# A change to a kernel

A Trainium2 kernel in Tile. Each change is traced through the code before it is run; then its result is given, and at the end why.

## The inputs

From the reference program:

~~~python
D_MODEL = 1024
BATCH = 1
SEQ = 512
DEPTH = 2
N_A_LAYERS = DEPTH // 2
N_B_LAYERS = DEPTH - N_A_LAYERS
PLE_DIM = 256
SSM_DIM = D_MODEL
SSM_GROUP_DIM = 16
SSM_GROUPS = SSM_DIM // SSM_GROUP_DIM
SSM_STATE = 64
SSM_CHUNK = 128
N_HEADS = 8
HEAD_DIM = 64
Q_BLOCK = 128
REL_BUCKETS = 32
REL_MAX_EXACT = REL_BUCKETS // 2
REL_MAX_DIST = 128
D_FF = 2816
CONV_WIDTH = 3
NEG_INF = -1e30
EPS = 1e-6
kernel_name = "yoco_s5_diffattn_convffn_hybrid"
~~~

The reference program's inputs, by name, type and shape:

~~~text
x: float32 [1, 512, 1024]
p: float32 [2, 1, 512, 256]
ssm_norm: float32 [1, 1024]
ssm_w_in: float32 [1, 1024, 1024]
ssm_log_dt: float32 [1, 64]
ssm_lambda_re: float32 [1, 64, 64]
ssm_lambda_im: float32 [1, 64, 64]
ssm_b_re: float32 [1, 64, 64, 16]
ssm_b_im: float32 [1, 64, 64, 16]
ssm_c_re: float32 [1, 64, 16, 64]
ssm_c_im: float32 [1, 64, 16, 64]
ssm_d: float32 [1, 1024]
ssm_w_glu: float32 [1, 1024, 2048]
kv_norm: float32 [1024]
kv_w: float32 [1024, 2048]
k_norm: float32 [64]
attn_norm: float32 [1, 1024]
attn_w_q: float32 [1, 1024, 1024]
q_norm: float32 [1, 64]
lambda_q1: float32 [1, 64]
lambda_k1: float32 [1, 64]
lambda_q2: float32 [1, 64]
lambda_k2: float32 [1, 64]
subln: float32 [1, 128]
attn_w_o: float32 [1, 1024, 1024]
rel_bias: float32 [32, 8]
ffn_norm: float32 [2, 1024]
ffn_w_up: float32 [2, 1024, 5632]
ffn_conv_w: float32 [2, 3, 5632]
ffn_conv_b: float32 [2, 5632]
ffn_w_down: float32 [2, 2816, 1024]
ple_norm: float32 [2, 1024]
ple_w_gate: float32 [2, 1024, 1024]
ple_w_proj: float32 [2, 256, 1024]
~~~

## The kernel

This version passes the check below. Parts that the changes do not touch are left out, as marked.

~~~python
import math
from contextlib import ExitStack, nullcontext
import numpy as np
import concourse.bass as bass
import concourse.tile as tile
from concourse import mybir
from concourse.masks import make_identity
F32 = mybir.dt.float32
F32R = mybir.dt.float32r
BF16 = mybir.dt.bfloat16
AF = mybir.ActivationFunctionType
ALU = mybir.AluOpType
AX = mybir.AxisListType
PSUM = bass.MemoryType.PSUM
P = 128
D = 1024
T = 512
NT = T // P
KD = D // P
DFF = 2816
NF = DFF // P
PLE = 256
EPS = 1e-6
NH = 8
SSM_GROUPS = 64
HD = 64
REL = 32
NEG_INF = -1e30
BANKS = {"mm": 2, "sc": 2, "aux": 2, "tp": 2}
U1 = {0: (0, 1), 1: (2, 3, 4), 2: (5, 6, 7)}
LAM_INIT = 0.8 - 0.6 * math.exp(-0.3)
def two_pi_parts():
    a = math.floor(2 * math.pi * 2 ** 9) / 2 ** 9
    b = math.floor((2 * math.pi - a) * 2 ** 21) / 2 ** 21
    return a, b, 2 * math.pi - a - b
MAGIC = 1.5 * 2.0 ** 23
TWO_PI = two_pi_parts()
LN2 = (math.floor(math.log(2.0) * 2 ** 14) / 2 ** 14, math.log(2.0) - math.floor(math.log(2.0) * 2 ** 14) / 2 ** 14)
PI_LOW = float(np.nextafter(np.float32(math.pi), np.float32(0)))
TURN = float(np.nextafter(np.float32(2 * math.pi), np.float32(0)))
class Trunk:
    def __init__(self, ctx, tc, io):
        self.tc, self.nc, self.io = tc, tc.nc, io
        nc = self.nc
        pool = lambda name, **k: ctx.enter_context(tc.tile_pool(name=name, **k))
# ... lines 46 to 49 left out
        self.ident = self.cpool.tile([P, P], F32, name="ident")
        make_identity(nc, self.ident)
        self.flip = self.cpool.tile([P, P], F32, name="flip")
        self.junk = self.cpool.tile([P, D], BF16, name="junk")
        self.mhalf = self.cpool.tile([P, 16], F32, name="mhalf")
        nc.vector.memset(self.mhalf, -0.5)
        nc.scalar.activation(self.junk[:, :16], self.mhalf, AF.Sin)
        self.cw = self.cpool.tile([P, 2 * NF, 4], F32, name="cw")
        self.neglam = self.cpool.tile([P, 1], F32, name="neglam")
        self.qgain = self.cpool.tile([P, 1], F32, name="qgain")
        self.gains = self.cpool.tile([P, 4, KD], F32, name="gains")
        self.xall = self.cpool.tile([P, NT, D], F32, name="x")
        self.x = [self.xall[:, t, :] for t in range(NT)]
        self.hTh = self.cpool.tile([P, KD, T], F32R, name="hTh")
        self.hTl = self.cpool.tile([P, KD, T], F32R, name="hTl")
        self.nw = self.nb = 0
        self.later, self.turns, self.last = [], [], None
    def bank(self, name, tag=None):
        if tag is None:
            tag = ("mm", "sc")[self.nb % 2]
            self.nb += 1
        return self.psum.tile([P, 512], F32, tag=tag, name=name, bufs=BANKS[tag])
    def stage(self, src):
        st = self.wpool.tile([P, 1024], F32, tag="wst", name=f"wst{self.nw}", bufs=5)
        self.nw += 1
        self.nc.sync.dma_start(st, src)
        return st
    def weight(self, src, g=None):
        return self.split(self.stage(src), g)
    def split(self, st, g=None):
        nc = self.nc
        hi = self.wpool.tile([P, 1024], F32R, tag="whi", name=f"hi_{st.name}")
        lo = self.wpool.tile([P, 1024], F32R, tag="wlo", name=f"lo_{st.name}")
# ... lines 83 to 91 left out
        return hi, lo
    def weights(self, src, g=None):
        return [self.weight(src[k], None if g is None else g[:, 2 * k:2 * k + 2]) for k in range(KD // 2)]
    def mm3(self, out, lhs, rhs, start, stop):
        nc = self.nc
        (ah, al), (bh, bl) = lhs, rhs
        nc.tensor.matmul(out, ah, bh, start=start, stop=False)
        nc.tensor.matmul(out, ah, bl, start=False, stop=False)
        nc.tensor.matmul(out, al, bh, start=False, stop=stop)
    def norm(self, nm):
        nc = self.nc
        g = self.npool.tile([P, D], F32, tag="gain", name=f"g_{nm}")
        nc.sync.dma_start(g, self.io[nm].broadcast_to([P, D]))
        def step(t):
            rs = self.npool.tile([P, 1], F32, tag="rs", name=f"rs_{nm}{t}", bufs=4)
            nc.gpsimd.tensor_tensor(rs, self.mean_square(t, nm), self.mhalf[:, 0:1], ALU.pow)
            xn = self.npool.tile([P, D], F32, tag="xn", name=f"xn_{nm}{t}")
            with self.tc.issue_after(self.turned.ins):
                nc.vector.scalar_tensor_tensor(xn, self.x[t], rs[:, 0:1], g, ALU.mult, ALU.mult)
            self.turns.append(lambda: [self.turn(xn, t, c, nm) for c in range(2)])
        return step
    def flush_turns(self, n=NT):
        todo, self.turns = self.turns[:n], self.turns[n:]
        for f in todo:
            f()
    def mean_square(self, t, nm):
        nc = self.nc
        ss = self.npool.tile([P, 1], F32, tag="ss", name=f"ss_{nm}{t}", bufs=4)
        nc.scalar.activation(self.junk, self.x[t], AF.Square, accum_out=ss)
        ms = self.npool.tile([P, 1], F32, tag="ms", name=f"ms_{nm}{t}", bufs=4)
        nc.vector.tensor_scalar(ms, ss, 1.0 / D, EPS, ALU.mult, ALU.add)
        return ms
    def turn(self, x, t, c, nm, tag="tp"):
        ps = self.bank(f"tp_{nm}{t}_{c}", tag)
        for j in range(4):
            k = 4 * c + j
            self.nc.tensor.transpose(ps[:, j * P:(j + 1) * P], x[:, k * P:(k + 1) * P], self.ident)
        self.split_hT(ps, 4 * c, t)
    def split_hT(self, ps, k, t):
        oh = self.hTh[:, k:k + 4, t * P:(t + 1) * P]
        ol = self.hTl[:, k:k + 4, t * P:(t + 1) * P]
        src = ps.rearrange("p (k t) -> p k t", k=4)
        self.copied = self.nc.scalar.copy(oh, src)
        self.turned = self.nc.vector.tensor_tensor(ol, src, oh.bitcast(F32), ALU.subtract)
    def load_conv(self, i):
        self.nc.sync.dma_start(self.cw, self.io["conv"][i])
    def ffn(self, i, nxt, order=(0, 1), before=None, after=None):
        nc, tc, io = self.nc, self.tc, self.io
        with ExitStack() as ctx:
            fp = ctx.enter_context(tc.tile_pool(name=f"ffn{i}", bufs=2))
            inter = {}
            for a, b in ((0, 12), (12, NF)):
# ... lines 144 to 155 left out
                for f in fs:
# ... lines 157 to 161 left out
                    ps = self.up_banks(i, f)
                    self.up(ps, w, slice(0, T))
                    inter[f] = self.conv_gate(i, f, fp, ps)
                for nb in range(2):
                    last = b == NF and nb == 1
                    n = nxt() if last else None
                    w = [self.weight(io["w_down"][i, nb, k // 2]) for k in range(a, b, 2)]
                    wk = lambda k: [p.rearrange("p (k n) -> p k n", k=2)[:, k % 2, :] for p in w[(k - a) // 2]]
                    po = [self.bank(f"dn{i}_{a}_{nb}_{t}") for t in range(NT)]
                    mid = a + 6 if last else b
                    def down(k, t):
                        self.mm3(po[t], [z[:, t * P:(t + 1) * P] for z in inter[k]], wk(k), k == a, k == b - 1)
# ... lines 174 to 176 left out
                    for t in range(NT):
                        for k in range(mid, b):
                            down(k, t)
                        if last and t:
                            n(t - 1)
                        self.add_x(t, nb, po[t])
# ... lines 183 to 185 left out
    def up_weights(self, i, f):
        return [self.weight(self.io["w_up"][i, f, c]) for c in range(2)]
    def up_banks(self, i, f):
        return [self.bank(f"up{i}_{f}_{s}") for s in range(2)]
    def up(self, ps, w, c, parts=(0, 1)):
        for s in parts:
            for k in range(KD):
                wk = [z.rearrange("p (k s n) -> p k s n", k=4, s=2)[:, k % 4, s, :] for z in w[k // 4]]
                self.mm3(ps[s][:, c], wk, (self.hTh[:, k, c], self.hTl[:, k, c]), k == 0, k == KD - 1)
    def conv_gate(self, i, f, fp, ps):
        nc = self.nc
        acc = []
        for s in range(2):
            n = f + s * NF
            c = fp.tile([P, T], F32, tag=f"acc{s}", name=f"acc{i}_{f}_{s}")
            nc.scalar.activation(c, ps[s], AF.Identity, bias=self.cw[:, n, 3:4], scale=self.cw[:, n, 2:3])
            nc.vector.scalar_tensor_tensor(c[:, 1:], ps[s][:, :T - 1], self.cw[:, n, 1:2], c[:, 1:], ALU.mult, ALU.add)
            nc.vector.scalar_tensor_tensor(c[:, 2:], ps[s][:, :T - 2], self.cw[:, n, 0:1], c[:, 2:], ALU.mult, ALU.add)
            acc.append(c)
        nc.scalar.activation(acc[0], acc[0], AF.Gelu_apprx_tanh)
        nc.vector.tensor_tensor(acc[1], acc[0], acc[1], ALU.mult)
        ih = fp.tile([P, T], F32R, tag="ih", name=f"ih{i}_{f}", bufs=14)
        il = fp.tile([P, T], F32R, tag="il", name=f"il{i}_{f}", bufs=14)
        nc.scalar.copy(ih, acc[1])
        nc.vector.tensor_tensor(il, acc[1], ih.bitcast(F32), ALU.subtract)
        return ih, il
    def ple(self, i, me, nxt=None):
        nc, tc, io = self.nc, self.tc, self.io
        with ExitStack() as ctx:
            pp = ctx.enter_context(tc.tile_pool(name=f"ple{i}", bufs=2))
            pT = self.weight(io["pT"][i])
            pk = lambda k, t: [z.rearrange("p (k t) -> p k t", k=2)[:, k, t * P:(t + 1) * P] for z in pT]
            for nb in range(2):
                n = nxt() if nb and nxt else None
                wp = self.weight(io["w_proj"][i, nb, 0])
                wpk = lambda k: [z.rearrange("p (k n) -> p k n", k=2)[:, k, :] for z in wp]
                w = self.weights(io["w_gate"][i, nb], self.gains[:, 2 + i])
                pg = [self.bank(f"pg{i}_{nb}_{t}") for t in range(NT)]
                early = NT if nxt else NT - 1
                if nb:
                    for t in range(early):
                        self.project_k(pg[t], w, t, 0, KD // 2)
                for t in range(NT):
                    pr = self.bank(f"pr{i}_{nb}_{t}", "aux")
                    for k in range(2):
                        self.mm3(pr, pk(k, t), wpk(k), k == 0, k == 1)
                    s = pp.tile([P, 512], F32, tag="sg", name=f"sg{i}_{nb}_{t}")
                    cols = [slice(0, 512)] if not nb or t < early else [slice(0, 256), slice(256, 512)]
                    for c in cols:
                        if c.start:
                            pg[t] = self.bank(f"pg{i}_{nb}_{t}b", "tp")
                        self.project_k(pg[t], w, t, KD // 2 if nb and t < early else 0, KD, c)
                        if n and t:
                            n(t - 1)
                        nc.scalar.activation(s[:, c], pg[t][:, c], AF.Sigmoid, scale=me.rs[:, t:t + 1])
                        nc.vector.tensor_tensor(s[:, c], pr[:, c], s[:, c], ALU.mult)
                        x = self.x[t][:, nb * 512:(nb + 1) * 512][:, c]
                        nc.vector.tensor_tensor(x, s[:, c], x, ALU.add)
                        if not nxt:
                            nc.sync.dma_start(io["out"][t, :, nb * 512:(nb + 1) * 512][:, c], x)
            if n:
                n(NT - 1)
            return n
    def ssm_load(self, sp):
        nc, io = self.nc, self.io
        xk = io["x"].rearrange("t p d -> (t p) d").rearrange("(k j) d -> k j d", j=4)
        par = sp.tile([P, 158], F32, name="s5", bufs=1)
        self.arena = [self.npool.tile([P, D], F32, tag="gain", name=f"arena{n}") for n in range(2)]
        nc.sync.dma_start(par, io["s5"])
        st = []
        for j in range(4):
            nc.sync.dma_start(self.x[j][:, :512], xk[:, j, :512])
            if j < 2:
                st.append(self.stage(io["w_in"][0, j]))
        for j in range(4):
            nc.sync.dma_start(self.x[j][:, 512:], xk[:, j, 512:])
            if j < 2:
                st.append(self.stage(io["w_in"][0, 2 + j]))
        self.gssm, self.maskS, self.dskip = par[:, :8], par[:, 8:10], par[:, 10:42]
        self.lr, self.li, self.grid, self.log_dt = par[:, 42:74], par[:, 74:106], par[:, 106:126], par[:, 126:]
        return st
    def ssm_params(self, sp):
        nc, io = self.nc, self.io
        n = [0, 0]
        arena, arena2 = self.arena
        def tl(shape=None):
            if shape is None:
                n[1] += 1
                o = 32 * (n[1] - 1)
                if o >= D:
                    assert o < D + 224
                    return arena2[:, o - D:o - D + 32]
                return arena[:, o:o + 32]
            n[0] += 1
            return sp.tile(list(shape), F32, name=f"sp{n[0]}", bufs=1)
        V, A_, S_, M_ = nc.vector, ALU.add, ALU.subtract, ALU.mult
        def tt(a, b, op, o=None):
            o = tl() if o is None else o
            V.tensor_tensor(o, a, b, op)
            return o
        def ts(a, s1, op0, s2=None, op1=None, o=None):
            o = tl() if o is None else o
            if op1 is None:
                V.tensor_scalar(o, a, s1, None, op0)
            else:
                V.tensor_scalar(o, a, s1, s2, op0, op1)
            return o
        lr, li, grid = self.lr, self.li, self.grid
        halfpi = self.halfpi = sp.tile([P, 1], F32, name="halfpi", bufs=1)
        V.memset(halfpi, math.pi / 2)
        itile = sp.tile([P, 32], mybir.dt.int32, name="sp_int", bufs=1)
        dt = self.exp(self.log_dt, tl, itile)
        mag = self.exp(tt(lr, dt, M_), tl, itile)
        th = tt(li, dt, M_)
        t = tl()
        turns = ts(th, 1.0 / (2 * math.pi), M_, MAGIC, A_, t)
# ... lines 302 to 310 left out
        nc.scalar.activation(sn, r, AF.Sin)
        nc.scalar.activation(cs, ab, AF.Sin, bias=halfpi[:, 0:1], scale=-1.0)
        co = self.co = tl((P, 2, 8, 2, 4, 4))
        pw = lambda i, n=1: [co[:, r, :, 1, :, i - 1:i - 1 + n] for r in range(2)]
# ... lines 315 to 317 left out
        def cmul(a, b, o):
            sh = list(o[0].shape)
            a = [z.broadcast_to(sh) for z in a]
            u, v = (z[:, :, :, :sh[3]] for z in cm)
            for k, op in ((0, S_), (1, A_)):
                tt(a[0], b[k], M_, u)
                tt(a[1], b[1 - k], M_, v)
                tt(u, v, op, o[k])
# ... lines 326 to 331 left out
        self.mag4 = tt(m2, m2, M_, tl((P, 32)))
        den = tt(tt(lr, lr, M_), tt(li, li, M_), A_)
        rden = tl()
        V.reciprocal(rden, den)
        fs = lambda i, n: [co[:, r, :, 0, :, i:i + n] for r in range(2)]
        f = first(fs(0, 1))
        am1, ai = ts(a1[0], -1.0, A_, o=by_batch(tl())), a1[1]
        lrb, lib, rdb = (by_batch(z) for z in (lr, li, rden))
        mul = lambda x, y: tt(x, y, M_, by_batch(tl()))
        add = lambda x, y, op: tt(x, y, op, by_batch(tl()))
        tt(add(mul(am1, lrb), mul(ai, lib), A_), rdb, M_, f[0])
        tt(add(mul(ai, lrb), mul(am1, lib), S_), rdb, M_, f[1])
        cmul(fs(0, 1), pw(1, 3), fs(1, 3))
        ph = ts(r, 2.0 / math.pi, M_)
# ... lines 346 to 351 left out
        big = [P, 32, 20]
        g3 = grid.rearrange("p (o n) -> p o n", o=1).broadcast_to(big)
        bc = lambda z: z.rearrange("p (n o) -> p n o", o=1).broadcast_to(big)
        V.tensor_tensor(fr, g3, bc(hi), M_)
        rn = arena2[:, 256:896].rearrange("p (q n) -> p q n", q=32)
        V.tensor_scalar(rn, fr, MAGIC, MAGIC, A_, S_)
        V.tensor_tensor(fr, fr, rn, S_)
        V.tensor_tensor(rn, g3, bc(lo), M_)
        V.tensor_tensor(fr, fr, rn, A_)
        self.frac = fr
        self.toep = [sp.tile([P, 512], F32, name=f"toep{n}", bufs=1) for n in range(2)]
        for t in self.toep:
            nc.gpsimd.memset(t, 0.0)
        self.decay = [sp.tile([P, 512], F32, name=f"decay{n}", bufs=1) for n in range(2)]
        for t in self.decay:
            nc.gpsimd.memset(t.rearrange("p (q k) -> p q k", q=4)[:, :, 0:1], 0.0)
        self.magic = tl((P, 1))
        nc.gpsimd.memset(self.magic, MAGIC)
    def exp(self, x, tl, itile):
        V, A_, S_, M_ = self.nc.vector, ALU.add, ALU.subtract, ALU.mult
# ... lines 372 to 385 left out
    def ssm_tables(self, sp, b):
# ... lines 387 to 389 left out
        s = sp.tile([P, 256], F32, tag="ang", name=f"ang{b}", bufs=1)
        v = s.rearrange("p (q a b) -> p q a b", q=4, a=4)
        a = fr[:, :, :4].rearrange("p q (a o) -> p q a o", o=1).broadcast_to(sh)
        c = fr[:, :, 4:].rearrange("p q (o b) -> p q o b", o=1).broadcast_to(sh)
        nc.vector.tensor_tensor(v, a, c, ALU.add)
        r = sp.tile([P, 256], F32, tag="rnd", name=f"rnd{b}", bufs=1)
        nc.scalar.activation(r, s, AF.Identity, bias=self.magic[:, 0:1])
        nc.vector.scalar_tensor_tensor(s, r, MAGIC, s, ALU.subtract, ALU.subtract)
        tab = sp.tile([P, 3, 4, P], F32, tag="tab", name=f"tab{b}", bufs=2)
        dk = self.decay[b % 2]
        m4 = self.mag4[:, 4 * b:4 * b + 4].rearrange("p (q o) -> p q o", o=1).broadcast_to([P, 4, P - 1])
        nc.gpsimd.tensor_copy(dk.rearrange("p (q k) -> p q k", q=4)[:, :, 1:], m4)
        half = lambda z: z.rearrange("p (q k) -> p q k", q=4)
        for i, sgn in ((0, 1), (2, -1)):
            nc.scalar.activation(tab[:, i, :, 64:], half(s), AF.Sin, scale=-sgn * TURN)
            nc.scalar.activation(mirror(tab[:, i, :, :64]), half(s), AF.Sin, scale=sgn * TURN)
        nc.scalar.activation(r, s, AF.Abs)
        nc.scalar.activation(tab[:, 1, :, 64:], half(r), AF.Sin, bias=self.halfpi[:, 0:1], scale=-TURN)
        nc.scalar.activation(mirror(tab[:, 1, :, :64]), half(r), AF.Sin, bias=self.halfpi[:, 0:1], scale=-TURN)
        return tab, dk
    def cprod(self, sp, m, b):
        V = self.nc.vector
        sh = [P, 8, 4, 16]
        wo = sp.tile([P, 2, 2, 4, 4, 16], F32, tag="wo", name=f"wo{b}", bufs=1)
        o = wo.rearrange("p r s q n c -> p r (s q) n c")
        t = sp.tile(sh, F32, tag="wot", name=f"wot{b}", bufs=1)
        k = [self.co[:, r, b].rearrange("p s q (n o) -> p (s q) n o", o=1).broadcast_to(sh) for r in range(2)]
        mr = [m[:, r].rearrange("p s q (o c) -> p (s q) o c", o=1).broadcast_to(sh) for r in range(2)]
        V.tensor_tensor(o[:, 0], k[0], mr[0], ALU.mult)
        V.tensor_tensor(t, k[1], mr[1], ALU.mult)
        V.tensor_tensor(o[:, 0], o[:, 0], t, ALU.subtract)
        t = sp.tile(sh, F32, tag="wot", name=f"wot2_{b}", bufs=1)
        V.tensor_tensor(o[:, 1], k[0], mr[1], ALU.mult)
        V.tensor_tensor(t, k[1], mr[0], ALU.mult)
        V.scalar_tensor_tensor(o[:, 1, :4], o[:, 1, :4], -1.0, t[:, :4], ALU.mult, ALU.subtract)
        V.tensor_tensor(o[:, 1, 4:], o[:, 1, 4:], t[:, 4:], ALU.add)
        return wo
    def pad(self, dst, src):
        for g in range(2):
            d = dst[:, :, :, g, :].rearrange("p (r q) n c -> p r q n c", r=2)
            self.nc.scalar.activation(d, src, AF.Copy, scale=self.maskS[:, g:g + 1])
    def ssm_coefs(self, sp, b):
        bc = sp.tile([P, 2, 2, 4, 16], F32, tag="bc", name=f"bc{b}", bufs=2)
        self.nc.sync.dma_start(bc, self.io["s5_bc"][b])
        return bc, self.cprod(sp, bc, b)
    def ssm_prep(self, sp, b, coefs):
        nc = self.nc
        bc, wo = coefs
        wp = sp.tile([P, 8, 4, 2, 16], F32, tag="wp", name=f"wp{b}", bufs=1)
        self.pad(wp, wo[:, :, 0])
        op = sp.tile([P, 8, 5, 2, 16], F32, tag="op", name=f"op{b}", bufs=2)
        self.pad(op[:, :, 1:], wo[:, :, 1])
        self.pad(op[:, :, 0:1], bc[:, :, 1].rearrange("p r q (o c) -> p r q o c", o=1))
        op = op.rearrange("p (r q) n g c -> p r q (n g c)", r=2)
        wp = wp.rearrange("p (r q) n g c -> p r q (n g c)", r=2)
        ctrl = sp.tile([P, 2, 512], F32, tag="ctrl", name=f"ctrl{b}", bufs=2)
        for r in range(2):
            ps = self.bank(f"ct{b}_{r}", "tp")
            for q in range(4):
                nc.tensor.transpose(ps[:, q * P:(q + 1) * P], wp[:, r, q, :], self.ident)
            nc.scalar.copy(ctrl[:, r, :], ps)
        return ctrl, wp, op
    def ssm_toep(self, sp, b, wp, op):
        nc = self.nc
        ps = self.bank(f"toep{b}", "tp")
        for q in range(4):
            for r in range(2):
                nc.tensor.matmul(ps[:32, q * P:(q + 1) * P], wp[:, r, q, 0:32], op[:, r, q, 0:128],
                                 start=(r == 0), stop=(r == 1))
        toep = self.toep[b % 2]
        tv = toep.rearrange("p (q n) -> p q n", q=4)
        pv = ps.rearrange("p (q n) -> p q n", q=4)
        dm = sp.tile([32, 4, 32], F32, tag="dm", name=f"dm{b}", bufs=1)
        nc.gpsimd.tensor_tensor(dm, self.ident[:32, :32].rearrange("p (o c) -> p o c", o=1).broadcast_to([32, 4, 32]),
                                self.dskip[:32, 4 * b:4 * b + 4].rearrange("p (q o) -> p q o", o=1).broadcast_to([32, 4, 32]),
                                ALU.mult)
        nc.scalar.copy(tv[96:, :, 32:], pv[:32, :, 32:])
        nc.vector.tensor_tensor(tv[96:, :, :32], pv[:32, :, :32], dm, ALU.add)
        for j in range(1, 4):
            nc.scalar.copy(tv[96 - 32 * j:P - 32 * j, :, 32 * j:], tv[96:, :, :P - 32 * j])
        return toep
    def ssm_turn_u(self, sp, b, U):
        nc = self.nc
        ps = self.bank(f"ut{b}", "tp")
        for q in range(4):
            nc.tensor.transpose(ps[:, q * P:(q + 1) * P], U[:, (4 * b + q) * P:(4 * b + q + 1) * P], self.ident)
        uc = sp.tile([P, 512], F32, tag="uc", name=f"uc{b}", bufs=2)
        nc.scalar.copy(uc, ps)
        return uc
    def ssm_inputs(self, b, uc, ctrl):
        v = [self.bank(f"v{b}_{r}", "aux") for r in range(2)]
        for r in range(2):
            for q in range(4):
                c = slice(q * P, (q + 1) * P)
                self.nc.tensor.matmul(v[r][:, c], ctrl[:, r, c], uc[:, c], start=True, stop=True)
        return v
    def ssm_states(self, sp, b, v, tab):
        nc, V = self.nc, self.nc.vector
        tab, dk = tab
        za = self.npool.tile([P, 2, 512], F32, tag="xn", name=f"za{b}")
        zb = self.npool.tile([P, 2, 512], F32, tag="xn", name=f"zb{b}")
        xs = self.npool.tile([P, 2, 512], F32, tag="gain", name=f"xs{b}")
        k4 = lambda z: z.rearrange("p r (q k) -> p r q k", q=4)
        new = lambda z: k4(z)[:, :, :, 1:]
        sh = [P, 2, 4, P - 1]
        both = lambda z, k: z.rearrange("p (r q k) -> p r q k", r=1, q=4)[:, :, :, k].broadcast_to(sh)
        pair = lambda i, d: bass.AP(tab.tensor, tab.offset + i * 512, [list(tab.ap[0]), [d * 512, 2], [P, 4], [1, P - 1]])
        for z in (za, zb, xs):
            nc.gpsimd.memset(k4(z)[:, :, :, 0:1], 0.0)
        old, now = slice(0, P - 1), slice(1, P)
        V.tensor_tensor(new(za), both(v[0], old), pair(1, -1), ALU.mult)
        V.tensor_tensor(new(zb), both(v[1], old), pair(2, -1), ALU.mult)
        V.tensor_tensor(za, za, zb, ALU.add)
        for r in range(2):
            V.tensor_tensor_scan(zb[:, r], dk, za[:, r], 0.0, ALU.mult, ALU.add)
        V.tensor_tensor(new(xs), both(zb[:, 0], now), pair(1, 1), ALU.mult)
        V.tensor_tensor(new(za), both(zb[:, 1], now), pair(0, 1), ALU.mult)
        V.tensor_tensor(xs, xs, za, ALU.add)
        return xs
    def ssm_out(self, sp, b, op, toep, uc, xs):
        nc = self.nc
        y = self.bank(f"y{b}", "tp")
        for q in range(4):
            c = slice(q * P, (q + 1) * P)
            nc.tensor.matmul(y[:, c], uc[:, c], toep[:, c], start=True, stop=False)
            for r in range(2):
                nc.tensor.matmul(y[:, c], xs[:, r, c], op[:, r, q, 32:], start=False, stop=r == 1)
        g = sp.tile([P, 4, 4, 32], F32, tag="g", name=f"g{b}", bufs=2)
        nc.scalar.activation(g.rearrange("p i q e -> p q i e"), y.rearrange("p (q i e) -> p q i e", q=4, i=4),
                             AF.Gelu_apprx_tanh)
        return g
    def ssm_turn(self, b, g):
        nc, V = self.nc, self.nc.vector
        ps = self.bank(f"gt{b}", "tp")
        for i in range(4):
            nc.tensor.transpose(ps[:, i * P:(i + 1) * P], g[:, i].rearrange("p q e -> p (q e)"), self.ident)
        oh = self.hTh[:, b, :].rearrange("p (k i) -> p k i", i=4)
        ol = self.hTl[:, b, :].rearrange("p (k i) -> p k i", i=4)
        src = ps.rearrange("p (i k) -> p k i", i=4)
        nc.scalar.copy(oh, src)
        V.tensor_tensor(ol, src, oh.bitcast(F32), ALU.subtract)
    def ssm(self, nxt):
        nc, tc, io = self.nc, self.tc, self.io
        with ExitStack() as ctx:
            sp = ctx.enter_context(tc.tile_pool(name="ssm", bufs=1))
            st = self.ssm_load(sp)
            n, copied = Raw(self, "ssm"), []
            u0 = Accumulate(self, io["w_in"][0], "u0")
            for c in range(2):
                for j in range(4):
                    self.turn(self.x[j], j, c, "ssm", ("tp", "aux")[j % 2])
                    if c == 0:
                        copied.append(self.copied)
                for k in range(4):
                    if k % 2 == 0:
                        i = 2 * c + k // 2
                        u0.w.append(self.split(st[i], self.gssm[:, 2 * i:2 * i + 2]))
                    u0.step(4 * c + k)
                if c == 0:
                    self.ssm_params(sp)
            for j in range(4):
                with tc.issue_after(copied[j].ins):
                    n.scale(j)
            U = self.xall.rearrange("p a b -> p (a b)")
            Uv = U.rearrange("p (q j e) -> p q j e", j=4, e=32)
            def done(nb):
                def f(j, ps):
                    nc.scalar.activation(Uv[:, nb * 16:(nb + 1) * 16, 3 - j, :], ps.rearrange("p (q e) -> p q e", e=32),
                                         AF.Copy, scale=n.rs[:, j:j + 1])
                return f
            for j in range(4):
                done(0)(j, u0.ps[j])
            gv = Accumulate(self, io["w_glu"][0], "gv0")
            u1 = Accumulate(self, io["w_in"][1], "u1", g=self.gssm)
            tab, coefs, prep, toep, uc, ins, xs, gs = ({} for _ in range(8))
            on = lambda n: 0 <= n < 8
            for b in range(-2, 11):
                if on(b + 1):
                    prep[b + 1] = self.ssm_prep(sp, b + 1, coefs[b + 1])
                if on(b):
                    xs[b] = self.ssm_states(sp, b, ins[b], tab[b])
                if on(b + 1):
                    uc[b + 1] = self.ssm_turn_u(sp, b + 1, U)
                    toep[b + 1] = self.ssm_toep(sp, b + 1, *prep[b + 1][1:])
                if on(b - 3):
                    gv.step(b - 3)
                if on(b - 1):
                    self.ssm_turn(b - 1, gs[b - 1])
                if on(b + 1):
                    ins[b + 1] = self.ssm_inputs(b + 1, uc[b + 1], prep[b + 1][0])
                if on(b):
                    gs[b] = self.ssm_out(sp, b, prep[b][2], toep[b], uc[b], xs[b])
                if on(b + 2):
                    tab[b + 2] = self.ssm_tables(sp, b + 2)
# ... lines 584 to 588 left out
                if on(b + 2):
                    coefs[b + 2] = self.ssm_coefs(sp, b + 2)
            self.load_x()
            self.load_conv(0)
            for nb in range(2):
                val = {}
                def keep(t, ps):
                    if t % 2 == 0:
                        val[t // 2] = sp.tile([P, 2, 512], F32, tag="ctrl", name=f"val{nb}_{t}", bufs=2)
                    nc.scalar.copy(val[t // 2][:, t % 2], ps)
                def gate(t, ps):
                    s = sp.tile([P, 512], F32, tag="g", name=f"gate{nb}_{t}", bufs=2)
                    nc.scalar.activation(s, ps, AF.Sigmoid)
                    nc.vector.tensor_tensor(s, s, val[t // 2][:, t % 2], ALU.mult)
                    self.add_x(t, nb, s)
# ... lines 604 to 606 left out
                else:
                    self.project(io["w_glu"][nb], f"gv{nb}", False, keep)
                self.project(io["w_glu"][nb + 2], f"gg{nb}", True, gate, nxt=nxt if nb else None, split=KD // 2 - 2 * nb)
    def load_tables(self):
        nc, io = self.nc, self.io
        a = self.tab = self.npool.tile([P, D], F32, tag="xn", name="tables_in")
        nc.vector.memset(a[:REL + 1, 640:640 + NH], NEG_INF)
        nc.sync.dma_start(a[:REL, 640:640 + NH], io["rel_bias"])
        nc.sync.dma_start(a[:REL + 1, :640], io["onehot"])
        nc.sync.dma_start(a[:, 704:704 + 4 * HD], io["lam"].broadcast_to([P, 4 * HD]))
        nc.sync.dma_start(a[:, 960:962], io["qk_norm"])
        nc.sync.dma_start(self.gains, io["gains"])
        nc.sync.dma_start(self.flip, io["flip"])
    def tables(self):
        nc, io, V = self.nc, self.io, self.nc.vector
        a = self.tab
        b = self.npool.tile([P, D], F32, tag="xn", name="tables_out")
# ... lines 624 to 628 left out
        self.rel = nc.dram_tensor("rel_scratch", (NH, 640), F32).ap()
# ... lines 630 to 638 left out
        V.scalar_tensor_tensor(self.qgain, qk[:, 0:1], HD ** -0.5, qk[:, 1:2], ALU.mult, ALU.mult)
    def strip(self, dst):
        src = bass.AP(self.rel.tensor, self.rel.offset, [[1, P], [640, NH], [1, T]])
        self.nc.scalar.dma_start(dst, src)
    def rhs(self, w, k):
        return [z.rearrange("p (k n) -> p k n", k=2)[:, k % 2, :] for z in w[k // 2]]
    def hT(self, k, t):
        c = slice(t * P, (t + 1) * P)
        return self.hTh[:, k, c], self.hTl[:, k, c]
    def project(self, src, nm, by_tokens, done, gain=None, nxt=None, split=KD // 2):
        n = nxt() if nxt else None
        w = self.weights(src, gain)
# ... lines 651 to 669 left out
    def flush(self, keep=0):
        n = len(self.later) - keep
        todo, self.later = self.later[:n], self.later[n:]
        for f in todo:
            f()
    def behind(self):
        return self.tc.issue_after(self.last.ins) if self.last else nullcontext()
    def project_t(self, w, nm, t, tag=None):
        ps = self.bank(f"{nm}_{t}", tag)
        self.project_k(ps, w, t, 0, KD)
        return ps
    def project_k(self, ps, w, t, k0, k1, c=slice(0, 512)):
        for k in range(k0, k1):
            self.mm3(ps[:, c], self.hT(k, t), [z[:, c] for z in self.rhs(w, k)], k == 0, k == KD - 1)
    def head_norm(self, ps, nb, t, dst, ap, nm, scale, ident, me):
        nc = self.nc
        v3 = lambda z: z.rearrange("p (a d) -> p a d", d=HD)
        kn = ap.tile([P, 512], F32, tag="tmp", name=f"{nm}n{nb}_{t}", bufs=3)
        nc.scalar.activation(kn, ps, AF.Square)
        ss = ap.tile([P, 8], F32, tag="ss", name=f"{nm}s{nb}_{t}", bufs=4)
        nc.vector.tensor_reduce(ss, v3(kn), AX.X, ALU.add)
        nc.vector.tensor_scalar(ss, ss, 1.0 / HD, me.em[:, t:t + 1], ALU.mult, ALU.add)
        rs = ap.tile([P, 8, 1], F32, tag="rs", name=f"{nm}r{nb}_{t}", bufs=4)
        nc.gpsimd.tensor_tensor(rs[:, :, 0], ss, self.mhalf[:, :8], ALU.pow)
        def rest():
            with self.behind():
                nc.vector.tensor_tensor(v3(kn), v3(ps), rs.broadcast_to([P, 8, HD]), ALU.mult)
            tp = self.bank(f"{nm}t{nb}_{t}", "tp")
            for j in range(4):
                nc.tensor.transpose(tp[:, j * P:(j + 1) * P], kn[:, j * P:(j + 1) * P], ident)
            out = dst[:, 4 * nb:4 * nb + 4, t * P:(t + 1) * P]
            src = tp.rearrange("p (h t) -> p h t", h=4)
            if scale is None:
                nc.scalar.copy(out, src)
            else:
                nc.scalar.activation(out, src, AF.Copy, scale=scale)
        self.later.append(rest)
    def attention(self, me, nxt):
        nc, tc, io = self.nc, self.tc, self.io
        with ExitStack() as ctx:
            ap = ctx.enter_context(tc.tile_pool(name="attn", bufs=1))
            strip = ap.tile([P, NH, T], F32, name="strip")
            kT = ap.tile([P, NH, T], F32, name="kT")
            qT = ap.tile([P, NH, T], F32, name="qT")
            v = ap.tile([P, NT, NH * 2 * HD], F32, name="v")
            sg = ap.tile([P, P], F32, name="sublng")
            c = (qT, kT, v, strip, sg, ap)
            def block(nm, src, g, done):
                w = self.weights(src, g)
                tag = None if nm[-1] == "0" else "mm"
                def unit(t):
                    ps = self.project_t(w, nm, t, tag)
                    self.flush(tag is None)
                    done(t, ps)
                return unit
            def keys(n):
                return block(f"k{n}", io["kv_w"][n], self.gains[:, 0], lambda t, ps: self.head_norm(ps, n, t, kT, ap, "k", None, self.ident, me))
            def values(n):
                def done(t, ps):
                    nc.scalar.activation(v[:, t, n * 512:(n + 1) * 512], ps, AF.Copy, scale=me.rs[:, t:t + 1])
                return block(f"v{n}", io["kv_w"][2 + n], self.gains[:, 0], done)
            def queries(n):
                return block(f"q{n}", io["w_q"][n], self.gains[:, 1],
                             lambda t, ps: self.head_norm(ps, n, t, qT, ap, "q", self.qgain[:, 0:1], self.flip, me))
# ... lines 734 to 740 left out
            def units(b, ts=range(NT)):
                u = []
                def unit(t):
                    if not u:
                        u.append(b(1))
                    u[0](t)
                return [lambda t=t: unit(t) for t in ts]
# ... lines 748 to 752 left out
            def turn():
                wo.extend(self.weights(io["w_o"][0]))
                self.load_conv(1)
                for qb in reversed(range(NT)):
                    self.turn_out(0, qb, v)
            def out(qb):
                return [] if qb < 2 else [lambda: self.turn_out(1, qb, v),
                                           lambda: self.add_x(qb, 0, self.project_t(wo, "wo0", qb, "mm"))]
# ... lines 761 to 778 left out
    def heads(self, hb, c, first, todo, done, lag=3):
        work = [(qb, i) for qb in reversed(range(NT)) for i in range(4)]
        rate = len(todo) / sum(qb + 1 for qb, i in work)
        due, st, norm, more = 0.0, [], None, []
        for n in range(len(work) + lag):
            if n < len(work):
                qb, i = work[n]
                if i == 0:
                    po = self.bank(f"o{qb}_{hb}", "aux")
                    r0 = c[-1].tile([P, 4], F32, tag="r0", name=f"r0_{qb}_{hb}", bufs=2)
# ... lines 789 to 809 left out
    def scores(self, qb, h, r0, c):
# ... lines 811 to 814 left out
        s = self.npool.tile([P, 2, T], F32, tag=("xn", "gain")[h % 2], name=f"s{nm}")
        mx = ap.tile([P, 2], F32, tag="mx", name=f"mx{nm}", bufs=4)
        sm = ap.tile([P, 2], F32, tag="sm", name=f"sm{nm}", bufs=4)
# ... lines 818 to 825 left out
        r1 = ap.tile([P, 2], F32, tag="r1", name=f"r1{nm}", bufs=4)
# ... lines 827 to 831 left out
    def values(self, qb, h, po, s, c):
        nc = self.nc
        v, ap = c[2], c[-1]
        w = (qb + 1) * P
        pt = self.bank(f"pt{qb}_{h}", "tp")
        for k in range(qb + 1):
            nc.tensor.transpose(pt[:, k * P:(k + 1) * P], s[:, k * P:(k + 1) * P], self.ident)
        aT = ap.tile([P, 512], F32, tag="tmp", name=f"aT{qb}_{h}", bufs=3)
        nc.scalar.copy(aT[:, :w], pt[:, :w])
        for k in range(qb + 1):
            nc.tensor.matmul(po, aT[:, k * P:(k + 1) * P], v[:, k, h * P:(h + 1) * P], start=(k == 0), stop=(k == qb))
    def sub_norm(self, qb, hb, po, r0, c):
        nc = self.nc
        v, sg, ap = c[2], c[4], c[5]
        sq = ap.tile([P, 4], F32, tag="osq", name=f"osq{qb}_{hb}", bufs=2)
        for i in range(4):
            nc.scalar.activation(self.junk[:, i * P:(i + 1) * P], po[:, i * P:(i + 1) * P], AF.Square,
                                 scale=r0[:, i:i + 1], accum_out=sq[:, i:i + 1])
        nc.vector.tensor_scalar(sq, sq, 1.0 / P, EPS, ALU.mult, ALU.add)
        rs = ap.tile([P, 4], F32, tag="ors", name=f"ors{qb}_{hb}", bufs=2)
        nc.gpsimd.tensor_tensor(rs, sq, self.mhalf[:, :4], ALU.pow)
        def rest():
            with self.behind():
                nc.vector.tensor_tensor(rs, rs, r0, ALU.mult)
            for i in range(4):
                nc.vector.scalar_tensor_tensor(v[:, qb, (4 * hb + i) * P:(4 * hb + i + 1) * P], po[:, i * P:(i + 1) * P],
                                               rs[:, i:i + 1], sg, ALU.mult, ALU.mult)
        return rest
    def turn_out(self, hb, qb, v):
        tp = self.bank(f"ot{qb}_{hb}", "tp")
        for i in range(4):
            self.nc.tensor.transpose(tp[:, i * P:(i + 1) * P], v[:, qb, (4 * hb + i) * P:(4 * hb + i + 1) * P], self.flip)
        self.split_hT(tp, 4 * hb, qb)
    def add_x(self, t, nb, ps):
        xs = self.x[t][:, nb * 512:(nb + 1) * 512]
        self.nc.vector.tensor_tensor(xs, ps, xs, ALU.add)
    def load_x(self, ts=range(NT)):
        for t in ts:
            self.nc.sync.dma_start(self.x[t], self.io["x"][t])
def mirror(z):
    ap = [list(d) for d in z.ap]
    n = ap[-1][1]
    ap[-1][0] *= -1
    return bass.AP(z.tensor, z.offset + n - 1, ap)
class Raw:
    def __init__(self, k, nm):
        self.k, self.nm = k, nm
        self.rs, self.em = (k.npool.tile([P, NT], F32, tag=n, name=f"{n}_{nm}") for n in ("rsx", "em"))
    def __call__(self, t):
        for c in range(2):
            self.k.turn(self.k.x[t], t, c, self.nm)
        self.scale(t)
    def scale(self, t):
        k = self.k
        ms = k.mean_square(t, self.nm)
        k.nc.gpsimd.tensor_tensor(self.rs[:, t:t + 1], ms, k.mhalf[:, 0:1], ALU.pow)
        k.nc.vector.tensor_scalar(self.em[:, t:t + 1], ms, EPS, None, ALU.mult)
class Accumulate:
    def __init__(self, k, src, nm, w=None, g=None):
        self.k, self.src, self.nm, self.w, self.g = k, src, nm, w or [], g
        self.ps = None
    def step(self, k):
        if self.ps is None:
            self.ps = [self.k.bank(f"{self.nm}_{t}") for t in range(NT)]
        if k // 2 >= len(self.w):
            self.w.append(self.k.weight(self.src[k // 2], None if self.g is None else self.g[:, k:k + 2]))
        for t in range(NT):
            self.k.mm3(self.ps[t], self.k.hT(k, t), self.k.rhs(self.w, k), k == 0, k == KD - 1)
def onehot():
    n = np.arange(T)
    f = np.float32
    big = np.maximum(n, REL // 2).astype(f)
    large = REL // 2 + (np.log(big / f(REL // 2)) / f(math.log(8.0)) * f(REL // 2)).astype(np.int32)
    bucket = np.where(n < REL // 2, n, np.minimum(large, REL - 1))
    o = np.zeros((REL + 1, 640), f)
    for m in range(640):
        o[bucket[511 - m] if m <= 511 else REL, m] = 1.0
    return o
def pack(inp):
    a = {k: np.asarray(v) for k, v in inp.items()}
    c = np.ascontiguousarray
    def rhs(w):
        k, n = w.shape[-2:]
        w = w.reshape(w.shape[:-2] + (k // 256, 2, 128, n // 512, 512))
        r = w.ndim - 5
        return c(w.transpose(*range(r), r + 3, r + 0, r + 2, r + 1, r + 4)).reshape(w.shape[:r] + (n // 512, k // 256, 128, 1024))
    L = a["ffn_w_up"].shape[0]
    o = {"x": c(a["x"].reshape(NT, P, D))}
    up = a["ffn_w_up"].reshape(L, 2, 4, P, 2, NF, P)
    o["w_up"] = c(up.transpose(0, 5, 1, 3, 2, 4, 6)).reshape(L, NF, 2, P, 1024)
    o["w_down"] = rhs(a["ffn_w_down"])
    o["w_gate"] = rhs(a["ple_w_gate"])
    o["w_proj"] = rhs(a["ple_w_proj"])
    cw = np.concatenate([a["ffn_conv_w"], a["ffn_conv_b"][:, None]], 1).reshape(L, 4, 2 * NF, P)
    o["conv"] = c(cw.transpose(0, 3, 2, 1))
    o["pT"] = c(a["p"].reshape(L, T, 2, P).transpose(0, 3, 2, 1)).reshape(L, P, 1024)
    for i in range(L):
        o[f"ffn_g{i}"] = a["ffn_norm"][i:i + 1]
    st = lambda n: a[n][0].reshape(32, 2, 64).transpose(1, 2, 0).reshape(P, 32)
    grid = np.tile(np.concatenate([16 * np.arange(4), np.arange(16) + 0.5]).astype(np.float32), (P, 1))
    mask = (np.arange(P)[:, None] // 64 == np.arange(2)[None]).astype(np.float32)
    dsk = np.tile(a["ssm_d"][0].reshape(32, 32).T, (4, 1))
    cols = lambda g: g.reshape(KD, P).T
    dt = np.repeat(a["ssm_log_dt"][0].reshape(32, 2).T, 64, axis=0)
    o["s5"] = np.concatenate([cols(a["ssm_norm"]), mask, dsk, st("ssm_lambda_re"), st("ssm_lambda_im"), grid, dt], 1)
    bm = lambda n: a[n][0].reshape(32, 2, 64, 16).transpose(1, 2, 0, 3).reshape(P, 8, 4, 16)
    cm = lambda n: a[n][0].reshape(32, 2, 16, 64).transpose(1, 3, 0, 2).reshape(P, 8, 4, 16)
    bc = np.stack([bm("ssm_b_re"), cm("ssm_c_re"), bm("ssm_b_im"), cm("ssm_c_im")], 0)
    o["s5_bc"] = c(bc.transpose(2, 1, 0, 3, 4)).reshape(8, P, 2, 2, 4, 16)
    o["w_in"] = rhs(a["ssm_w_in"][0])
    o["w_glu"] = rhs(a["ssm_w_glu"][0])
    o["kv_w"] = rhs(a["kv_w"])
    o["w_q"] = rhs(a["attn_w_q"][0])
    o["w_o"] = rhs(a["attn_w_o"][0])
    o["gains"] = c(np.stack([cols(g) for g in (a["kv_norm"], a["attn_norm"], *a["ple_norm"])], 1))
    o["subln"] = a["subln"]
    o["lam"] = np.concatenate([a[n] for n in ("lambda_q1", "lambda_k1", "lambda_q2", "lambda_k2")], 1)
    o["qk_norm"] = c(np.stack([np.tile(a["q_norm"][0], 2), np.tile(a["k_norm"], 2)], 1))
    o["rel_bias"] = a["rel_bias"]
    o["onehot"] = onehot()
    o["flip"] = np.eye(P, dtype=np.float32)[::-1]
    return o
def trunk(tc, io):
    with ExitStack() as ctx:
        k = Trunk(ctx, tc, io)
        k.ssm(lambda: k.norm("ffn_g0"))
        n = k.ffn(0, lambda: Raw(k, "ple0"), before=k.load_tables, after=k.tables)
        n = k.ple(0, n, lambda: Raw(k, "kvq"))
        k.attention(n, lambda: k.norm("ffn_g1"))
        n = k.ffn(1, lambda: Raw(k, "ple1"), order=(1, 0))
        k.ple(1, n)
def kernel(**inputs):
    import concourse.bacc as bacc
    from concourse.bass_utils import run_bass_kernel_spmd
    nc = bacc.Bacc("TRN2", target_bir_lowering=False, num_devices=1)
    arrays, io = {}, {}
    for name, a in pack(inputs).items():
        a = np.ascontiguousarray(a)
        arrays[f"in_{name}"] = a
        io[name] = nc.dram_tensor(f"in_{name}", a.shape, mybir.dt.from_np(a.dtype), kind="ExternalInput").ap()
    io["out"] = nc.dram_tensor("out_0", (NT, P, D), F32, kind="ExternalOutput").ap()
# ... lines 973 to 977 left out
~~~

## The check

Each version is built for the chip and then run in the instruction-level simulator with its race detector on. The run must end, and the outputs must be finite and agree with the reference within bounds. A version can fail by a data race, a semaphore race, a deadlock, NaN or inf, wrong values, a read of memory that it has not written, or a refusal by the build. The simulator fills memory that was never written with NaN and refuses most reads of bytes that still belong to an earlier tile. Tile gives a tile its slot at its first write; tiles of one tag take their slots in the order in which the code first writes them, while other ready work may be reordered; a deadlock over slots is found when the kernel is built.

## Change 1, to the kernel above

~~~diff
--- before.py
+++ after.py
@@ -249,7 +249,7 @@
     def ssm_load(self, sp):
         nc, io = self.nc, self.io
         xk = io["x"].rearrange("t p d -> (t p) d").rearrange("(k j) d -> k j d", j=4)
-        par = sp.tile([P, 158], F32, name="s5", bufs=1)
+        par = sp.tile([P, 160], F32, name="s5", bufs=1)
         self.arena = [self.npool.tile([P, D], F32, tag="gain", name=f"arena{n}") for n in range(2)]
         nc.sync.dma_start(par, io["s5"])
         st = []
@@ -262,7 +262,8 @@
             if j < 2:
                 st.append(self.stage(io["w_in"][0, 2 + j]))
         self.gssm, self.maskS, self.dskip = par[:, :8], par[:, 8:10], par[:, 10:42]
-        self.lr, self.li, self.grid, self.log_dt = par[:, 42:74], par[:, 74:106], par[:, 106:126], par[:, 126:]
+        self.lr, self.li, self.grid, self.log_dt = par[:, 42:74], par[:, 74:106], par[:, 106:126], par[:, 126:158]
+        self.mask32 = par[:32, 158:]
         return st
     def ssm_params(self, sp):
         nc, io = self.nc, self.io
@@ -410,8 +411,8 @@
     def cprod(self, sp, m, b):
         V = self.nc.vector
         sh = [P, 8, 4, 16]
-        wo = sp.tile([P, 2, 2, 4, 4, 16], F32, tag="wo", name=f"wo{b}", bufs=1)
-        o = wo.rearrange("p r s q n c -> p r (s q) n c")
+        wo = sp.tile([P, 2, 2, 4, 5, 16], F32, tag="wo", name=f"wo{b}", bufs=3)
+        o = wo.rearrange("p r s q n c -> p r (s q) n c")[:, :, :, 1:, :]
         t = sp.tile(sh, F32, tag="wot", name=f"wot{b}", bufs=1)
         k = [self.co[:, r, b].rearrange("p s q (n o) -> p (s q) n o", o=1).broadcast_to(sh) for r in range(2)]
         mr = [m[:, r].rearrange("p s q (o c) -> p (s q) o c", o=1).broadcast_to(sh) for r in range(2)]
@@ -423,50 +424,44 @@
         V.tensor_tensor(t, k[1], mr[0], ALU.mult)
         V.scalar_tensor_tensor(o[:, 1, :4], o[:, 1, :4], -1.0, t[:, :4], ALU.mult, ALU.subtract)
         V.tensor_tensor(o[:, 1, 4:], o[:, 1, 4:], t[:, 4:], ALU.add)
+        self.nc.gpsimd.tensor_copy(wo[:, :, 1, :, 0, :], m[:, :, 1])
         return wo
-    def pad(self, dst, src):
-        for g in range(2):
-            d = dst[:, :, :, g, :].rearrange("p (r q) n c -> p r q n c", r=2)
-            self.nc.scalar.activation(d, src, AF.Copy, scale=self.maskS[:, g:g + 1])
     def ssm_coefs(self, sp, b):
         bc = sp.tile([P, 2, 2, 4, 16], F32, tag="bc", name=f"bc{b}", bufs=2)
         self.nc.sync.dma_start(bc, self.io["s5_bc"][b])
-        return bc, self.cprod(sp, bc, b)
-    def ssm_prep(self, sp, b, coefs):
-        nc = self.nc
-        bc, wo = coefs
-        wp = sp.tile([P, 8, 4, 2, 16], F32, tag="wp", name=f"wp{b}", bufs=1)
-        self.pad(wp, wo[:, :, 0])
-        op = sp.tile([P, 8, 5, 2, 16], F32, tag="op", name=f"op{b}", bufs=2)
-        self.pad(op[:, :, 1:], wo[:, :, 1])
-        self.pad(op[:, :, 0:1], bc[:, :, 1].rearrange("p r q (o c) -> p r q o c", o=1))
-        op = op.rearrange("p (r q) n g c -> p r q (n g c)", r=2)
-        wp = wp.rearrange("p (r q) n g c -> p r q (n g c)", r=2)
+        return self.cprod(sp, bc, b)
+    def ssm_prep(self, sp, b, wo):
+        nc = self.nc
+        wp = sp.tile([P, 2, 4, 4, 2, 16], F32, tag="wp", name=f"wp{b}", bufs=1)
+        for g in range(2):
+            nc.scalar.activation(wp[:, :, :, :, g, :], wo[:, :, 0, :, 1:, :], AF.Copy, scale=self.maskS[:, g:g + 1])
+        wp = wp.rearrange("p r q n g c -> p r q (n g c)")
         ctrl = sp.tile([P, 2, 512], F32, tag="ctrl", name=f"ctrl{b}", bufs=2)
         for r in range(2):
             ps = self.bank(f"ct{b}_{r}", "tp")
             for q in range(4):
                 nc.tensor.transpose(ps[:, q * P:(q + 1) * P], wp[:, r, q, :], self.ident)
             nc.scalar.copy(ctrl[:, r, :], ps)
-        return ctrl, wp, op
-    def ssm_toep(self, sp, b, wp, op):
+        return ctrl, wp, wo
+    def ssm_toep(self, sp, b, wp, wo):
         nc = self.nc
         ps = self.bank(f"toep{b}", "tp")
         for q in range(4):
             for r in range(2):
-                nc.tensor.matmul(ps[:32, q * P:(q + 1) * P], wp[:, r, q, 0:32], op[:, r, q, 0:128],
-                                 start=(r == 0), stop=(r == 1))
+                nc.tensor.matmul(ps[:32, q * 64:(q + 1) * 64], wp[:, r, q, 0:32],
+                                 wo[:, r, 1, q, :4, :].rearrange("p n c -> p (n c)"), start=(r == 0), stop=(r == 1))
         toep = self.toep[b % 2]
-        tv = toep.rearrange("p (q n) -> p q n", q=4)
-        pv = ps.rearrange("p (q n) -> p q n", q=4)
-        dm = sp.tile([32, 4, 32], F32, tag="dm", name=f"dm{b}", bufs=1)
-        nc.gpsimd.tensor_tensor(dm, self.ident[:32, :32].rearrange("p (o c) -> p o c", o=1).broadcast_to([32, 4, 32]),
-                                self.dskip[:32, 4 * b:4 * b + 4].rearrange("p (q o) -> p q o", o=1).broadcast_to([32, 4, 32]),
+        tv = toep.rearrange("p (q g n) -> p q g n", q=4, g=2)
+        dm = sp.tile([P, 4, 32], F32, tag="dm", name=f"dm{b}", bufs=1)[96:]
+        nc.gpsimd.tensor_tensor(dm, self.ident[96:, 96:].rearrange("p (o c) -> p o c", o=1).broadcast_to([32, 4, 32]),
+                                self.dskip[96:, 4 * b:4 * b + 4].rearrange("p (q o) -> p q o", o=1).broadcast_to([32, 4, 32]),
                                 ALU.mult)
-        nc.scalar.copy(tv[96:, :, 32:], pv[:32, :, 32:])
-        nc.vector.tensor_tensor(tv[96:, :, :32], pv[:32, :, :32], dm, ALU.add)
+        for g in range(2):
+            nc.scalar.activation(tv[96:, :, g, :], ps[:32, :256].rearrange("p (q n) -> p q n", q=4), AF.Copy,
+                                 scale=self.mask32[:, g:g + 1])
+        nc.vector.tensor_tensor(tv[96:, :, :, :16], tv[96:, :, :, :16], dm.rearrange("p q (g c) -> p q g c", g=2), ALU.add)
         for j in range(1, 4):
-            nc.scalar.copy(tv[96 - 32 * j:P - 32 * j, :, 32 * j:], tv[96:, :, :P - 32 * j])
+            nc.scalar.copy(tv[96 - 32 * j:P - 32 * j, :, :, 16 * j:], tv[96:, :, :, :64 - 16 * j])
         return toep
     def ssm_turn_u(self, sp, b, U):
         nc = self.nc
@@ -504,20 +499,25 @@
             V.tensor_tensor_scan(zb[:, r], dk, za[:, r], 0.0, ALU.mult, ALU.add)
         V.tensor_tensor(new(xs), both(zb[:, 0], now), pair(1, 1), ALU.mult)
         V.tensor_tensor(new(za), both(zb[:, 1], now), pair(0, 1), ALU.mult)
-        V.tensor_tensor(xs, xs, za, ALU.add)
-        return xs
-    def ssm_out(self, sp, b, op, toep, uc, xs):
-        nc = self.nc
-        y = self.bank(f"y{b}", "tp")
+        return xs, za
+    def ssm_out(self, sp, b, wo, toep, uc, xs):
+        nc = self.nc
+        y = [self.bank(f"y{b}_{g}", "tp") for g in range(2)]
         for q in range(4):
-            c = slice(q * P, (q + 1) * P)
-            nc.tensor.matmul(y[:, c], uc[:, c], toep[:, c], start=True, stop=False)
-            for r in range(2):
-                nc.tensor.matmul(y[:, c], xs[:, r, c], op[:, r, q, 32:], start=False, stop=r == 1)
-        g = sp.tile([P, 4, 4, 32], F32, tag="g", name=f"g{b}", bufs=2)
-        nc.scalar.activation(g.rearrange("p i q e -> p q i e"), y.rearrange("p (q i e) -> p q i e", q=4, i=4),
-                             AF.Gelu_apprx_tanh)
-        return g
+            c, d = slice(q * P, (q + 1) * P), slice(q * 64, (q + 1) * 64)
+            for g in range(2):
+                nc.tensor.matmul(y[g][:, d], uc[:, c], toep[:, q * P + 64 * g:q * P + 64 * g + 64], start=True, stop=False)
+            for z in xs:
+                for r in range(2):
+                    for g in range(2):
+                        h = slice(64 * g, 64 * g + 64)
+                        nc.tensor.matmul(y[g][:, d], z[h, r, c], wo[h, r, 1, q, 1:, :].rearrange("p n c -> p (n c)"),
+                                         start=False, stop=r == 1 and z is xs[-1])
+        out = sp.tile([P, 4, 4, 32], F32, tag="g", name=f"g{b}", bufs=2)
+        for g in range(2):
+            nc.scalar.activation(out[:, :, :, 16 * g:16 * g + 16].rearrange("p i q c -> p q i c"),
+                                 y[g][:, :256].rearrange("p (q i c) -> p q i c", q=4, i=4), AF.Gelu_apprx_tanh)
+        return out
     def ssm_turn(self, b, g):
         nc, V = self.nc, self.nc.vector
         ps = self.bank(f"gt{b}", "tp")
@@ -930,10 +930,11 @@
     st = lambda n: a[n][0].reshape(32, 2, 64).transpose(1, 2, 0).reshape(P, 32)
     grid = np.tile(np.concatenate([16 * np.arange(4), np.arange(16) + 0.5]).astype(np.float32), (P, 1))
     mask = (np.arange(P)[:, None] // 64 == np.arange(2)[None]).astype(np.float32)
+    mask32 = (np.arange(P)[:, None] // 16 % 2 == np.arange(2)[None]).astype(np.float32)
     dsk = np.tile(a["ssm_d"][0].reshape(32, 32).T, (4, 1))
     cols = lambda g: g.reshape(KD, P).T
     dt = np.repeat(a["ssm_log_dt"][0].reshape(32, 2).T, 64, axis=0)
-    o["s5"] = np.concatenate([cols(a["ssm_norm"]), mask, dsk, st("ssm_lambda_re"), st("ssm_lambda_im"), grid, dt], 1)
+    o["s5"] = np.concatenate([cols(a["ssm_norm"]), mask, dsk, st("ssm_lambda_re"), st("ssm_lambda_im"), grid, dt, mask32], 1)
     bm = lambda n: a[n][0].reshape(32, 2, 64, 16).transpose(1, 2, 0, 3).reshape(P, 8, 4, 16)
     cm = lambda n: a[n][0].reshape(32, 2, 16, 64).transpose(1, 3, 0, 2).reshape(P, 8, 4, 16)
     bc = np.stack([bm("ssm_b_re"), cm("ssm_c_re"), bm("ssm_b_im"), cm("ssm_c_im")], 0)
~~~

### Trace

**Step 1. The hunks.**
- H1: `par` grows from 158 to 160 columns.
- H2: `log_dt` becomes `par[:, 126:158]`; new `mask32 = par[:32, 158:]`.
- H3: tag "wo" gains a slot n = 0 (5 in place of 4), `bufs` goes 1 to 3; `o` covers n = 1..4.
- H4a: a GpSimd copy fills `wo[:, :, 1, :, 0, :]`; `pad` and tag "op" go; `wp` is masked directly.
- H4b: `ssm_toep` writes 64 columns per q in a "tp" bank; `dm` moves to partitions 96..127; `toep` is laid out (q g n c).
- H5a: the final add of `ssm_states` goes; `xs, za` are returned (tags "gain", "xn").
- H5b: `ssm_out` uses two "tp" banks and K = 64 matmuls; two Gelu writes into tag "g".
- H6: `mask32` is appended to "s5".

**Step 2. `par`.** Columns: 8 + 2 + 32 + 32 + 32 + 20 + 32 + 2 = 160, which matches the tile. `log_dt` keeps 32 columns. The DMA into `par` writes `mask32` before any read.

**Step 3. Unwritten bytes of `wo`.** Written: n = 1..4 for both s, and n = 0 for s = 1. Is `wo[:, :, 0, :, 0, :]` read?
- `ssm_prep` reads `wo[:, :, 0, :, 1:, :]`.
- `ssm_toep` reads `wo[:, r, 1, q, :4, :]`.
- `ssm_out` reads `wo[h, r, 1, q, 1:, :]`.

None touches it. The merge `(s q)` has strides 320 and 80 with q = 4, so it merges. `(n c)` over n = 1..4 is a contiguous run of 64.

**Step 4. Operand shapes.** The copy is `[P, 2, 4, 16]` on both sides, SBUF to SBUF, legal for GpSimd. In `ssm_prep` the source is `[P, 2, 4, 4, 16]` with strides 640, 80, 16, 1: three free dims once (n c) is merged. The destination has strides 512, 128, 32, 1. The Trainium skill, "SBUF — State Buffer", describes an operand as a start address with the 4-D tensor layout, and four free dims fit that. Whether each opcode takes all four, the Trainium skill does not say, which leaves a small chance of refusal.

**Step 5. Slots of "wo".** `coefs[b + 2]` is written at the end of trip b. Its last reader is `ssm_out(b + 2)` in trip b + 2.
- Trip -2 writes wo0, trip -1 writes wo1, trip 0 writes wo2.
- Trip 1 writes wo3 into the slot of wo0, last read in trip 0.
- Trip 5 writes wo7 into the slot of wo4, last read in trip 4.

Every release lies earlier in program order, so three slots suffice. Space per partition: "wo" goes from 2048 to 3 × 5120 bytes? One tile is 2·2·4·5·16 = 1280 floats = 5120 bytes; the old one was 1024 floats = 4096 bytes, not 2048. Growth is 15360 − 4096 = 11264. Tag "op" frees 2 × 5120 = 10240. Net growth is about 1 KiB; the pool lines are left out, so the total cannot be formed.

**Step 6. Toeplitz values.** Old: `wp[:, r, q, 0:32]` (masked by g) against the masked `op` gave a nonzero only where row g equals column g'. New: the right side is unmasked, so `ps[(g, c), (n, c')]` sums over the states of group g only, because `wp` is still masked. Expanding with `mask32[:, g]`, where row p has g = p // 16 % 2, zeroes the rows of the other group. This equals the old block, reordered from (n g c) to (g n c).

The skip term: `dm[p, q, e] = ident[96 + p, 96 + e] · dskip[96 + p, 4b + q]`. `dsk` is tiled 4 times over 32 rows, so rows 96..127 repeat rows 0..31. It is added at `tv[96:, :, :, :16]`, which is n = 0, with e = (g c). That agrees with the old placement.

Shifts: j = 1 writes rows 64..95, columns 16..63, from columns 0..47; j = 3 writes rows 0..31, columns 48..63. The columns below 16j keep the zeros of `nc.gpsimd.memset(t, 0.0)`, and no batch writes them.

**Step 7. Partition starts.** The mask activation reads `ps[:32]` and `mask32` at partition 0 and writes at 96; input and scale share a start. The VectorE add has both SBUF inputs at 96, the GpSimd product likewise. The Trainium skill, "VectorE: DVE Perf Modes", states that differing starts of two SBUF inputs are refused or may hang; the `[96:]` on `dm` closes that.

**Step 8. PSUM groups.** In `ssm_toep`, group q (start at r = 0, stop at r = 1) ends before q + 1 starts. In `ssm_out`, bank `y[g]` gets for q = 0 one `start=True` matmul on columns 0..63, then four accumulations, with the stop at `za`, r = 1. For q = 1 the start clears the bits of the bank, but the data of q = 0 is finished and stays. For q = 3 the columns are 192..255, and the Gelu reads `[:, :256]`, all written. The two g groups sit in separate banks, so neither start clears the other.

**Step 9. Row tiles.** `z[h, r, c]` and `wo[h, ...]` both start at partition 0 or 64. The Trainium skill, "PSUM — Partial Sum Buffer", warns that different row tiles of one tiling mode must not write one bank together. Rows 0..63 write only `y[0]` and rows 64..127 only `y[1]`, two live tiles in two banks. What remains is the full-height `uc` matmul next to a half-height matmul in the same bank: the start before the z matmuls, and the start of q + 1 after them. A full-height matmul occupies all row groups, so it overlaps the rows of the half tile and is not a disjoint tile. Matmuls start and end in program order. How the race detector rates this pair is not settled by the printed lines; it is the open risk.

**Step 10. Output values.** The old sum was (xs + za) against the masked `op`; restricting K to `h` equals masking, and the sum is linear in xs and za. Column i uses n = i + 1, as `op[..., 32:]` did. `out[p, i, q, 16g + c]` keeps the layout that `ssm_turn` reads. Column 0 of `za` is zero after the memset and the add 0 + 0.

**Step 11. Slots of "tp", "xn", "gain".** Order in a middle trip: ct0, ct1, ut, toep, gt, y0, y1, with 2 slots. y0 needs the release of toep, and y1 that of gt; both have ScalarE or VectorE readers that come earlier and do not depend on y. The next ct0 and ct1 wait for the Gelu reads, which come earlier in the code. `za` now lives until `ssm_out(b)`; `za` of trip b + 1 is first written later, so no cycle forms, only a later start. Tile orders the TensorE reads of `za` after its last VectorE write. Lines 584 to 588 of `ssm` are left out.

**Step 12. Weighing.** No certain fault was found. The possible ones are, in order: a refusal of a four-dim operand or of the extra 1 KiB at build, then a bank conflict between matmuls of different heights. The riskiest new access is the K = 64 accumulation, closed by `y = [self.bank(f"y{b}_{g}", "tp") for g in range(2)]`. The version is expected to pass.

Verdict before the run: it passes the check (chance of passing: 77 in 100).

### Result

The version passed the check.

## Why change 1 passed

A near version failed with a data race:

~~~text
PsumBankConflict: PSUM bank conflict (core 0): PE WRITE(y0_588) and the earlier PE WRITE(y0_588) both use PSUM bank 0, partitions 0-31, and nothing orders them: the earlier instruction is PE instruction #199 and engine PE is only synchronized with PE instructions through #176. PSUM collision: two Tensor Engine matmuls from different row tiles (stationary operands at SBUF partitions 0 and 64, tiling mode 64x128) write the same PSUM bank quadrant (partitions 0-127 and 0-127) without ordering. The PE array runs different row tiles of one tiling mode concurrently; on trn2 this is NRT error 1004 (PSUM_COLLISION) at 4 or more fp32 columns per matmul and silently wrong sums at 1-2 columns.
[cut]
~~~

From that version to this one:

~~~diff
--- before.py
+++ after.py
@@ -503,19 +503,20 @@
     def ssm_out(self, sp, b, wo, toep, uc, xs):
         nc = self.nc
-        y = self.bank(f"y{b}", "tp")
+        y = [self.bank(f"y{b}_{g}", "tp") for g in range(2)]
         for q in range(4):
-            c = slice(q * P, (q + 1) * P)
-            nc.tensor.matmul(y[:, c], uc[:, c], toep[:, c], start=True, stop=False)
+            c, d = slice(q * P, (q + 1) * P), slice(q * 64, (q + 1) * 64)
+            for g in range(2):
+                nc.tensor.matmul(y[g][:, d], uc[:, c], toep[:, q * P + 64 * g:q * P + 64 * g + 64], start=True, stop=False)
             for z in xs:
                 for r in range(2):
                     for g in range(2):
                         h = slice(64 * g, 64 * g + 64)
-                        nc.tensor.matmul(y[:, q * P + 64 * g:q * P + 64 * g + 64], z[h, r, c],
-                                         wo[h, r, 1, q, 1:, :].rearrange("p n c -> p (n c)"), start=False,
-                                         stop=r == 1 and z is xs[-1])
-        g = sp.tile([P, 4, 4, 32], F32, tag="g", name=f"g{b}", bufs=2)
-        nc.scalar.activation(g.rearrange("p i q (g c) -> p (q g) i c", g=2), y.rearrange("p (q i c) -> p q i c", q=8, i=4),
-                             AF.Gelu_apprx_tanh)
-        return g
+                        nc.tensor.matmul(y[g][:, d], z[h, r, c], wo[h, r, 1, q, 1:, :].rearrange("p n c -> p (n c)"),
+                                         start=False, stop=r == 1 and z is xs[-1])
+        out = sp.tile([P, 4, 4, 32], F32, tag="g", name=f"g{b}", bufs=2)
+        for g in range(2):
+            nc.scalar.activation(out[:, :, :, 16 * g:16 * g + 16].rearrange("p i q c -> p q i c"),
+                                 y[g][:, :256].rearrange("p (q i c) -> p q i c", q=4, i=4), AF.Gelu_apprx_tanh)
+        return out
     def ssm_turn(self, b, g):
         nc, V = self.nc, self.nc.vector
~~~

The exposed place is the accumulation in `ssm_out`. The change drops the masked `op` and contracts each group over 64 partitions: `z[h, r, c]` with `h = slice(64 * g, 64 * g + 64)` starts at partition 0 for g = 0 and at 64 for g = 1. The inner loop alternates g, so two row tiles of one tiling mode are issued back to back. The rule is the one that step 9 cited: different row tiles may not access one bank at the same time, and software must keep them apart. The message states the same rule.

The near version wrote both tiles into one `y = self.bank(f"y{b}", "tp")`, at disjoint columns `q * P + 64 * g`. The message names two PE writes to `y0_588`, with stationary operands at partitions 0 and 64, and nothing ordering them. Disjoint columns do not help, since the collision goes by bank and quadrant, and both writes cover partitions 0-127.

This version closes it with `y = [self.bank(f"y{b}_{g}", "tp") for g in range(2)]`: rows 0..63 write only `y[0]`, rows 64..127 only `y[1]`. The kernel before the change also used one `y` bank, but `xs[:, r, c]` spanned all 128 partitions, so no second row tile existed.

The trace in hindsight. Step 9 decided it: it named the row-tile rule and the two-bank line, the line that the near version lacks. Step 5 wrote "goes from 2048"; the old `wo` held 1024 floats, 4096 bytes, and the step corrected this itself. Its other counts hold: 15360 − 4096 − 10240 = 1024. The result settles, for the build and the simulator, the operands of step 4, the space of step 5 and the full-height matmul beside a half-height one in step 9; that pair was not run on a chip. Steps 5 and 11 noted left-out lines, the pools and part of the loop in `ssm`.

To carry over. When a change replaces a masked 128-partition contraction by matmuls on partition slices that start at 0 and 64, check that each slice writes its own PSUM bank. Disjoint columns of one bank do not separate row tiles.
